# A change to a kernel

A Trainium2 kernel in raw Bass. Each change is traced through the code before it is run; then its result is given, and at the end why.

## The inputs

From the reference program:

~~~python
D_MODEL = 1024
BATCH = 1
SEQ = 1024
DEPTH = 2
DEC_BATCH = 8
DEC_SEQ = 8
PAST_LEN = 2048
PAGE_SIZE = 128
DIFF_HEADS = 4
DIFF_HEAD_DIM = 64
DIFF_QK_DIM = 2 * DIFF_HEAD_DIM
DIFF_V_DIM = 2 * DIFF_HEAD_DIM
DIFF_WIDTH = DIFF_HEADS * DIFF_V_DIM
CONV_WIDTH = 512
CONV_K = 3
EVEN_IN = 4 * DIFF_HEADS * DIFF_HEAD_DIM + 2 * DIFF_WIDTH + 4 * CONV_WIDTH
EVEN_MIX = DIFF_WIDTH + CONV_WIDTH
GLA_HEADS = 4
GLA_DK = 128
GLA_DV = 256
GLA_KEY_WIDTH = GLA_HEADS * GLA_DK
GLA_WIDTH = GLA_HEADS * GLA_DV
GLA_RANK = 16
GLA_TAU = 16.0
GLA_CHUNK = 64
ODD_IN = 2 * GLA_KEY_WIDTH + 2 * GLA_WIDTH + GLA_RANK
QBLOCK = 128
N_EVEN = (DEPTH + 1) // 2
N_ODD = DEPTH // 2
EPS = 1e-5
NEG = -1e30
kernel_name = 'hybrid_diffattn_shortconv_gla_step'
_drawn_inputs = setup_inputs
def setup_inputs(seed: int = 0) -> dict:
    key = jax.random.key(seed)
    ks = jax.random.split(key, 20)
    f32 = jnp.float32
    n_pages = PAST_LEN // PAGE_SIZE
    n_used = DEC_BATCH * n_pages
    n_phys = n_used + max(n_used // 4, 1)
    def nrm(k, shape, s):
        return jax.random.normal(k, shape, f32) * s
    page_table = jax.random.permutation(ks[6], n_phys)[:n_used].reshape(DEC_BATCH, n_pages).astype(jnp.int32)
    return {
        'x_prompt': nrm(ks[0], (BATCH, SEQ, D_MODEL), 1.0),
        'x_sample': nrm(ks[1], (DEC_BATCH, DEC_SEQ, D_MODEL), 1.0),
        'cache_k': nrm(ks[2], (N_EVEN, n_phys, PAGE_SIZE, DIFF_HEADS, DIFF_QK_DIM), 1.0),
        'cache_v': nrm(ks[3], (N_EVEN, n_phys, PAGE_SIZE, DIFF_HEADS, DIFF_V_DIM), 1.0),
        'state_conv': nrm(ks[4], (N_EVEN, DEC_BATCH, CONV_K - 1, CONV_WIDTH), 1.0),
        'state_gla': nrm(ks[5], (N_ODD, DEC_BATCH, GLA_HEADS, GLA_DK, GLA_DV), 1.0),
        'page_table': page_table,
        'norm_w': 1.0 + nrm(ks[7], (DEPTH, D_MODEL), 0.01),
        'norm_f': 1.0 + nrm(ks[8], (D_MODEL,), 0.01),
        'w_in_even': nrm(ks[9], (N_EVEN, D_MODEL, EVEN_IN), D_MODEL ** -0.5),
        'w_out_even': nrm(ks[10], (N_EVEN, EVEN_MIX, D_MODEL), EVEN_MIX ** -0.5),
        'diff_lambda': nrm(ks[11], (N_EVEN, 4, DIFF_HEAD_DIM), 0.1),
        'diff_subln_w': 1.0 + nrm(ks[12], (N_EVEN, DIFF_V_DIM), 0.01),
        'conv_w': nrm(ks[13], (N_EVEN, CONV_K, CONV_WIDTH), CONV_K ** -0.5),
        'w_in_odd': nrm(ks[14], (N_ODD, D_MODEL, ODD_IN), D_MODEL ** -0.5),
        'w_gate_up': nrm(ks[15], (N_ODD, GLA_RANK, GLA_KEY_WIDTH), GLA_RANK ** -0.5),
        'b_gate': nrm(ks[16], (N_ODD, GLA_KEY_WIDTH), 0.1),
        'gla_norm_w': 1.0 + nrm(ks[17], (N_ODD, GLA_DV), 0.01),
        'w_out_odd': nrm(ks[18], (N_ODD, GLA_WIDTH, D_MODEL), GLA_WIDTH ** -0.5),
    }
def setup_inputs(seed=0):
    import zlib
    import numpy as np
    out = dict(_drawn_inputs(seed))
    spreads = {}
    factors = {'norm_w': 2.794, 'norm_f': 5.97, 'diff_subln_w': 8.0, 'gla_norm_w': 8.0}
    for name, (base, spread) in spreads.items():
        noise = np.random.default_rng([zlib.crc32(name.encode()), seed]).standard_normal(out[name].shape)
        drawn = base * np.exp(spread * noise) if base else spread * noise
        out[name] = __import__('jax').numpy.asarray(drawn.astype(out[name].dtype))
    for name, factor in factors.items():
        out[name] = (out[name] * factor).astype(out[name].dtype)
    return out
~~~

## The kernel

This version passes the check below. Parts that the changes do not touch are left out, as marked.

~~~python
import math
from contextlib import ExitStack
import concourse.bass as bass
from concourse import mybir
F32 = mybir.dt.float32
F32R = mybir.dt.float32r
BF16 = mybir.dt.bfloat16
I32 = mybir.dt.int32
ACT = mybir.ActivationFunctionType
ALU = mybir.AluOpType
AX = mybir.AxisListType.X
ds = bass.ds
P = 128
EPS = 1e-5
NEG = -1e30
class Chain:
    def __init__(self, eng, sem):
        self.eng, self.sem, self.base, self.k = eng, sem, 0, 0
    def link(self, ins):
        ins.then_inc(self.sem, 1)
        self.k += 1
        self.eng.wait_ge(self.sem, self.base + self.k)
    def enter(self, i, per, first=0):
        self.start = self.base + self.k
        self.base, self.k, self.per = i * per + (self.start - first * per), 0, per
    def leave(self, trips):
        assert self.k == self.per, (self.k, self.per)
        self.base, self.k = self.start + trips * self.per, 0
def build_step(nc, a, o, scr):
    D = a["norm_w"].shape[1]
    SEQ = a["x_prompt"].shape[1]
    DB, DS = a["x_sample"].shape[:2]
    NS = DB * DS
    TOK = SEQ + NS
    NT = SEQ // P
    KT = D // P
# ... lines 37 to 41 left out
    DV = a["state_gla"].shape[4]
    GH = a["state_gla"].shape[2]
    CW = a["conv_w"].shape[2]
    CH = 256
# ... lines 46 to 52 stand in the diff
    HALVES = [64, 32, 16, 8, 4, 2, 1]
    assert P == PAGE and NS == 64 and HW == 512 and D == 1024 and GH == H == 4
    NQ = H * 2 * DS
    QB = NQ + 2 * DS
# ... lines 57 to 63 stand in the diff
    with top:
        def sem(n):
            return top.enter_context(nc.semaphore(n))
        def sb(n, shape, dt=F32, where=top):
            return where.enter_context(nc.sbuf_tensor(n, shape, dt))
# ... lines 69 to 73 left out
        decay_m = sb("decay_m", [P, 11, P])
# ... lines 75 to 89 left out
        xh = sb("xh", [P, KT, TOK], F32R, pj)
        xl = sb("xl", [P, KT, TOK], F32R, pj)
        wraw = sb("wraw", [P, 2, KT, CH], F32, pj)
        wh = sb("wh", [P, 2, KT, CH], F32R, pj)
        wl = sb("wl", [P, 2, KT, CH], F32R, pj)
        stage = sb("stage", [P, 2, TOK], F32, pj)
# ... lines 96 to 143 left out
        gl = ExitStack()
        woh = sb("woh", [P, KT, D], F32R, gl)
        wol = sb("wol", [P, KT, D], F32R, gl)
# ... lines 147 to 156 stand in the diff
        ks = sb("ks", [P, GH, P], F32, gl)
        kst = sb("kst", [P, GH * P], F32, gl)
        xlev = sb("xlev", [P, 2, GH, P], F32, gl)
        aT = sb("aT", [P, GH, P], F32, gl)
        v_tok = sb("v_tok", [P, GH * DV], F32, gl)
# ... lines 162 to 172 stand in the diff
        y_o = v_m
        mt = free[:, 3 * GH * DV:4 * GH * DV].rearrange("p (m t) -> p m t", t=P)
        ps = top.enter_context(nc.psum_tensor("ps", [P, 8, 512], F32))
        phase_end = sem("phase_end")
        passed_pe, passed_dve, passed_pool = sem("passed_pe"), sem("passed_dve"), sem("passed_pool")
# ... lines 178 to 188 left out
        def rd(t):
            return t.bitcast(F32)
        def wait_apart(eng, passed, *waits):
            for q, n in waits:
                eng.wait_ge(q, n)
            eng.sem_inc(passed, 1)
# ... lines 195 to 209 left out
        norms = [Norm(0), Norm(1)]
        projs = [Proj(0), Proj(1)]
# ... lines 212 to 252 left out
        ge_ready = sem("ge_ready")
# ... lines 254 to 266 left out
        up_in = sem("up_in")
# ... lines 268 to 277 stand in the diff
        vT_ready = sem("vT_ready")
# ... lines 279 to 285 stand in the diff
        ks_ready = sem("ks_ready")
# ... lines 287 to 295 left out
        m_mixed = sem("m_mixed")
# ... lines 297 to 312 left out
        w1_v = a["w_in_odd"][0].rearrange("(k p) n -> p k n", p=P)
# ... lines 314 to 325 left out
        def acc(m):
            return ps[:, 3 * m:3 * m + 3, :].rearrange("p a b -> p (a b)")
        @block.sync
        def _(sp):
# ... lines 330 to 340 left out
            def stream(p, view, n):
                for s in range(2):
                    sp.dma_start(wraw[:, s], view[:, :, s * CH:(s + 1) * CH]).then_inc(p.raw_in[s], 16)
                with sp.Fori(1, n // 2) as j:
                    for s in range(2):
                        sp.wait_ge(p.lo, 2 * j + s - 1)
                        sp.dma_start(wraw[:, s], view[:, :, ds((2 * j + s) * CH, CH)]).then_inc(p.raw_in[s], 16)
# ... lines 348 to 358 left out
            def key_pages(b, first):
                for s in range(4):
                    if not first:
                        sp.wait_ge(kT_ready, (PAGES + 1) * b + 4 * s + 4 - (PAGES + 1))
                    for g in range(4):
                        page = sp.value_load(pages_sb[0:1, ds(b * PAGES + 4 * s + g, 1)], min_val=0, max_val=NPHYS - 1)
                        sp.dma_start(kring[:, s, g, :], ck[ds(page, 1), :, :].rearrange("a p d -> p (a d)")).then_inc(k_page[s], 16)
# ... lines 366 to 374 left out
            for u in range(2 * H):
                sp.dma_start(branch[:, u, :], a0[12 + u if u < H else 24 + u]).then_inc(gates_in if u < H else products_in, 16)
            sp.wait_ge(norms[0].xs_ready, NT + 1)
            sp.dma_start(norm_bc[:, :], a["norm_w"][1:2, :].to_broadcast([P, D])).then_inc(norm_in, 16)
# ... lines 379 to 417 stand in the diff
                sp.dma_start(s0_b[:, b], s0v[b]).then_inc(s0_in[b], 16)
# ... lines 419 to 432 left out
        def _(pool):
            ch = Chain(pool, pool_step)
            def sel(view, pattern, base, mult, fill, op=ALU.is_ge):
                ch.link(pool.affine_select(out=view, in_=view, pattern=pattern, compare_op=op, fill=fill,
                                           base=base, channel_multiplier=mult))
# ... lines 438 to 489 left out
            for h in range(H):
# ... lines 491 to 515 left out
                for b in range(DB):
                    c0 = UP + b * (2 + DS)
# ... lines 518 to 524 left out
            def new_rows(b):
                pool.dma_start(k_new[:, :], ks_b[ds(b, 1), :, :].rearrange("a s d -> (a s) d")).then_inc(new_in, 16)
                pool.dma_start(v_new[:, :], vs_b[ds(b, 1), :, :].rearrange("a s d -> (a s) d")).then_inc(new_in, 16)
# ... lines 528 to 540 left out
            pool.wait_ge(conv_out, 32)
# ... lines 542 to 564 stand in the diff
                else:
                    ch.link(pool.tensor_copy(e_last[:, :, 0:1], ee[:, 0, :, P - 1:P]))
# ... lines 567 to 586 stand in the diff
        def _(act):
# ... lines 588 to 592 left out
            def norm_high(n):
                def high(t, slot, c0, n0):
                    for q in range(2):
                        act.wait_ge(n.T_ready, 2 * t + q + 1)
                        src = ps[:, 2 * slot + q, :].rearrange("p (k i) -> p k i", i=P)[:, :, P - n0:P]
                        act.activation(xh[:, 4 * q:4 * q + 4, ds(c0, n0)], src, ACT.Copy).then_inc(n.hi, 1)
# ... lines 599 to 602 left out
            def norm_stats(n):
                for t in range(NT + 1):
                    if n is norms[0] and t in (0, 4):
                        act.wait_ge(x_in[t // 4], 16 if t == 0 else 32)
                        if t == 4:
# ... lines 608 to 618 stand in the diff
                        return
                    for m in range(2):
                        u = 4 * j + 2 * s + m
                        if gate:
                            act.wait_ge(p.acc_ready, u + 1)
                            act.wait_ge(p.acc_used, u)
# ... lines 625 to 667 stand in the diff
                    act.wait_ge(kv_T, 18 * h + n + 1)
                    act.activation(dst, ps[:, 4 + n % 2, 0:width], ACT.Copy).then_inc(sem_, 1)
                act.wait_ge(kv_out, 64 * h)
                act.wait_ge(o_ready, NT * h)
                for n in range(6):
                    row, t0 = (k_row, v_row)[n // 3], 4 * (n % 3)
# ... lines 674 to 739 left out
            for h in range(H):
# ... lines 741 to 745 left out
                act.activation(xh[:, H + h, :], branch[:, H + h, :], ACT.Copy).then_inc(br_hi, 1)
# ... lines 747 to 749 left out
                act.activation(xh[:, h, :], att_g[:, h % 2, :], ACT.Copy).then_inc(mix_hi, 1)
            barrier(act, 3)
            high_parts(po, D // CH, None, NT + 1)
# ... lines 753 to 775 stand in the diff
                    act.wait_ge(e_ready, 9 * c + l + 1)
# ... lines 777 to 782 left out
                    act.activation(ee[:, l % 2, :, :].rearrange("p h i -> p (h i)"), ps[:, (1 + l) % 2, :],
                                   ACT.Exp, scale=1.0 / 16).then_inc(e_exp, 1)
            def gated(c):
                act.wait_ge(m_mixed, c + 1)
                act.wait_ge(y_ready, 2 * c)
                act.activation(mh[:, :, :], mt[:, :, :], ACT.Copy).then_inc(mh_ready, 1)
# ... lines 789 to 815 left out
            front(0, 0, 0, 9)
# ... lines 817 to 823 stand in the diff
            body(NT - 1, 1, NT // 2 - 1)
# ... lines 825 to 830 left out
        def _(v):
            ch = Chain(v, dve_step)
            def normalize(n, ready):
                def scale(t, s):
# ... lines 835 to 841 left out
                def low(t, slot, c0, n0):
                    for q in range(2):
                        v.wait_ge(n.hi, 2 * t + q + 1)
                        src = ps[:, 2 * slot + q, :].rearrange("p (k i) -> p k i", i=P)[:, :, P - n0:P]
                        v.tensor_tensor(xl[:, 4 * q:4 * q + 4, ds(c0, n0)], src, rd(xh[:, 4 * q:4 * q + 4, ds(c0, n0)]),
                                        ALU.subtract).then_inc(n.lo, 1)
# ... lines 848 to 851 left out
                with v.Fori(0, NT // 2 - 1) as j:
                    for s in range(2):
                        low(2 * j + s, s, (2 * j + s) * P, P)
                        scale(2 * j + s + 2, s)
                low(NT - 2, 0, (NT - 2) * P, P)
# ... lines 857 to 889 stand in the diff
            v.tensor_reduce(lam_s[:, 0:2], lam_pr, AX, ALU.add).then_inc(lam_ready, 1)
# ... lines 891 to 895 left out
            ch.link(v.tensor_scalar(vec[:, 12:13], vec[:, 12:13], 1.0 - LAM0, None, ALU.mult))
# ... lines 897 to 903 stand in the diff
                v.wait_ge(att_in, 80 * h + 80)
                for w in range(2):
                    r = slice(w * DH, (w + 1) * DH)
                    ch.link(v.tensor_copy(q_pair[r, :, ds(h, 1), w * DS:(w + 1) * DS].rearrange("p b a s -> p b (a s)"),
                                          q_in[r, SEQ:TOK].rearrange("p (b s) -> p b s", s=DS)))
                for i in range(NT):
# ... lines 910 to 914 left out
                    v.tensor_scalar(st[:, 2:4], st[:, 0:2], -SC, None, ALU.mult).then_inc(m_ready, 1)
# ... lines 916 to 986 left out
            for h in range(H):
# ... lines 988 to 991 left out
                v.tensor_tensor(att_g[:, h % 2, :], att_g[:, h % 2, :], branch[:, h, :], ALU.mult).then_inc(mixed, 1)
# ... lines 993 to 998 left out
            v.sem_inc(po.acc_used, 1)
            with v.Fori(0, D // CH // 2) as j:
                for s in range(2):
                    for t in range(NT + 1):
                        n = (NT + 1) * s + t
                        r = slice(0, P) if t < NT else slice(64, P)
                        v.wait_ge(po.acc_ready, 2 * (NT + 1) * j + n + 1)
                        x = x1[r, t, ds((2 * j + s) * CH, CH)]
# ... lines 1007 to 1015 stand in the diff
                    out = mt.rearrange("p (h d) i -> p h d i", d=2)[:, :, d, :]
# ... lines 1017 to 1033 stand in the diff
                for w, m0 in ((0, GH), (1, 0)):
                    src = qk_c[:, s, m0:m0 + GH, :].rearrange("p h (n two r) -> p (h n) two r", two=2, r=hf)
# ... lines 1036 to 1044 left out
            def low(c):
                v.wait_ge(mh_ready, c + 1)
                v.wait_ge(y_ready, 2 * c)
                v.tensor_tensor(ml[:, :, :], mt, rd(mh[:, :, :]), ALU.subtract).then_inc(ml_ready, 1)
# ... lines 1049 to 1053 left out
            def out_norm(c, t):
                v.wait_ge(y_rstd, c + 1)
                v.scalar_tensor_tensor(out=y_o[:, :], in0=x1[:, ds(t, 1), :].rearrange("p a d -> p (a d)"), scalar=rstd[:, 0:1],
                                       in1=norm_bc[:, :], op0=ALU.mult, op1=ALU.mult).then_inc(y_norm, 1)
            def levels(c, s, halves, after_first=None):
                L = len(halves)
                first = HALVES.index(halves[0])
                v.wait_ge(g_zero, 2 if isinstance(c, int) and c == NT else 1)
# ... lines 1062 to 1066 left out
            def state(c):
                v.wait_ge(sd_ready, c + 1)
                for h in range(GH):
                    v.scalar_tensor_tensor(out=st_g[:, h, :], in0=st_g[:, h, :], scalar=e_last[:, h, 0:1],
# ... lines 1071 to 1078 stand in the diff
                residual(c - 1, c - 1, slice(0, P))
# ... lines 1080 to 1086 stand in the diff
            levels(0, 0, HALVES)
            state(0)
# ... lines 1089 to 1098 left out
            for b in range(DB):
# ... lines 1100 to 1105 left out
                v.tensor_scalar(v_m, v_tok[:, :], decay_m[:, 9, i:i + 1], None, ALU.mult).then_inc(vm_ready, 1)
                v.wait_ge(sdb_ready, b + 1)
                for h in range(GH):
                    ins = v.scalar_tensor_tensor(out=s0_b[:, b % 2, h, :], in0=s0_b[:, b % 2, h, :], scalar=e_last[:, h, b:b + 1],
# ... lines 1110 to 1116 stand in the diff
            barrier(v, 6)
        @block.tensor
        def _(pe):
            def transposes(n):
                def tile(t, s):
                    pe.wait_ge(n.xs_ready, t + 1)
                    if not (isinstance(t, int) and t < 2):
                        pe.wait_ge(n.lo, 2 * t - 2)
# ... lines 1125 to 1134 left out
            def split_product(out, lh, ll, rh, rl, k, last):
# ... lines 1136 to 1165 stand in the diff
            pe.wait_ge(st_in, 16)
            for j in range(4):
# ... lines 1168 to 1174 stand in the diff
                def bank_free(n):
# ... lines 1176 to 1181 left out
                for n in range(6):
                    src, t0 = (k_in, v_in)[n // 3], 4 * (n % 3)
                    bank_free(n)
                    for t in range(t0, min(t0 + 4, NT + 1)):
                        c0 = t * P if t < NT else TOK - P
# ... lines 1187 to 1312 left out
            with pe.Fori(0, D // CH // 2) as j:
                for s in range(2):
                    pe.wait_ge(po.lo, 2 * j + s + 1)
                    for t in range(NT + 1):
                        n = (NT + 1) * s + t
                        pe.wait_ge(po.acc_used, 2 * (NT + 1) * j + max(n - 5, 0) + 1)
                        c0 = t * P if t < NT else TOK - P
                        for k in range(KT):
                            ins = split_product(ps[:, n % 6, 0:CH], xh[:, k, c0:c0 + P], xl[:, k, c0:c0 + P],
                                                wh[:, s, k, :], wl[:, s, k, :], k, k == KT - 1)
# ... lines 1323 to 1345 stand in the diff
                for n in range(2):
                    for k in range(KT):
# ... lines 1348 to 1366 left out
            def middle(c, s, L):
# ... lines 1368 to 1376 stand in the diff
                for h in range(GH):
# ... lines 1378 to 1381 left out
                if not (isinstance(c, int) and c == 0):
                    pe.wait_ge(m_mixed, c)
# ... lines 1384 to 1426 left out
                ins.then_inc(r_ready, 1)
            def chunk(c, s, use, L=7):
# ... lines 1429 to 1435 stand in the diff
                if isinstance(c, int) and c == NT:
                    out_sample(c)
# ... lines 1438 to 1444 stand in the diff
            with pe.Fori(0, NT // 2 - 1) as j:
                chunk(2 * j + 1, 1, j)
# ... lines 1447 to 1454 left out
def kernel(**inputs):
# ... lines 1456 to 1465 left out
    B, T, D = inputs['x_prompt'].shape
    b, t, _ = inputs['x_sample'].shape
    L, _, _, H, K = inputs['cache_k'].shape
    V = inputs['cache_v'].shape[4]
    _, _, C1, CW = inputs['state_conv'].shape
    LO, _, GH, GK, GV = inputs['state_gla'].shape
    shapes = {
# ... lines 1473 to 1476 left out
        'gla_prompt': (LO, B, GH, GK, GV), 'gla_sample': (LO, b, GH, GK, GV),
# ... lines 1478 to 1484 stand in the diff
~~~

## The check

Each version is built for the chip and then run in the instruction-level simulator with its race detector on. The run must end, and the outputs must be finite and agree with the reference within bounds. A version can fail by a data race, a semaphore race, a deadlock, NaN or inf, wrong values, a read of memory that it has not written, or a refusal by the build. The simulator fills memory that was never written with NaN and refuses most reads of bytes that still belong to an earlier tile. The race detector takes semaphore waits and drains, with what follows from them, as order. Queue order serves between TensorE's matmuls and transposes, except in the row-tile case below; on another engine it does not order a compute instruction's write after an earlier compute instruction's read, whatever the distance. It also counts as data races, when nothing orders them, two engines on one PSUM bank and 32-partition quadrant, reads included; two matmuls from different row tiles of one tiling mode into one bank and quadrant; and two Pool instructions in which different Q7 cores both read or both write the same 16 partitions, the cores being counted from each operand's start partition. A wait on an engine's compute instruction covers its earlier compute instructions. Most reads of SBUF or PSUM bytes last written under another tensor's name are refused, padding included.

## Change 1, to the kernel above

~~~diff
--- before.py
+++ after.py
@@ -46,7 +46,7 @@
     NCH0 = a["w_in_even"].shape[2] // CH
     NCH1 = (a["w_in_odd"].shape[2] - 16) // CH
     ODD = a["w_in_odd"].shape[2]
-    GATES = (3, NCH0 // 2 - 1)
+    GATES = [(3, NCH0 // 2 - 1), (4, 5)]
     SC = DH ** -0.5
     LAM0 = 0.8 - 0.6 * math.exp(0.0)
     QK_SC = float(P) ** -0.5
@@ -57,7 +57,8 @@
     UP = 2 + SEQ
     UW = UP + DB * (2 + DS) - 2
     TS = [(0, 512), (512, 1024), (1024, TOK)]
-    act0, act1 = scr
+    act0, act1, log_a = scr
+    la_d = log_a.rearrange("(t p) n -> t p n", p=P)
     a0 = act0.rearrange("(m p) t -> m p t", p=P)
     a1 = act1.rearrange("(m p) t -> m p t", p=P)
     top = ExitStack()
@@ -147,10 +148,7 @@
         qk_c = sb("qk_c", [P, 2, 2 * GH, P], F32, gl)
         v_c = sb("v_c", [P, 2, 2 * GH, P], F32, gl)
         g_c = sb("g_c", [P, 2, 2 * GH, P], F32, gl)
-        lr_c = sb("lr_c", [17, 2, P], F32, gl)
-        w_up = sb("w_up", [17, GH * P], F32, gl)
-        zt = sb("zt", [P, GH * P], F32, gl)
-        la = sb("la", [P, GH * P], F32, gl)
+        la = sb("la", [P, 2, GH * P], F32, gl)
         ee = sb("ee", [P, 2, GH, P], F32, gl)
         e_last = sb("e_last", [P, GH, DB], F32, gl)
         qb = sb("qb", [P, GH, P], F32, gl)
@@ -162,11 +160,14 @@
         st_g = sb("st_g", [P, GH, DV], F32, gl)
         sq1 = sb("sq1", [P, 2, GH, P], F32, gl)
         rs1 = sb("rs1", [P, GH * P], F32, gl)
-        sg = sb("sg", [P, 2 * GH, P], F32, gl)
         mh = sb("mh", [P, 2 * GH, P], F32R, gl)
         ml = sb("ml", [P, 2 * GH, P], F32R, gl)
         gl.close()
         free = attT[:, :, :].rearrange("p h t -> p (h t)")
+        lr_all = free[0:17, 0:TOK]
+        w_up = free[0:17, TOK:TOK + GH * P]
+        zt = free[:, TOK + GH * P:TOK + 3 * GH * P].rearrange("p (s n) -> p s n", s=2)
+        la_w = free[:, TOK + 3 * GH * P:TOK + 5 * GH * P].rearrange("p (s n) -> p s n", s=2)
         s0_b = free[:, 0:2 * GH * DV].rearrange("p (s h v) -> p s h v", s=2, h=GH)
         wo_raw = free[:, 0:2 * KT * P].rearrange("p (s k n) -> p s k n", s=2, k=KT)
         v_m = free[:, 2 * GH * DV:3 * GH * DV]
@@ -268,10 +269,13 @@
         g_in = [sem(f"g_in{s}") for s in range(2)]
         g_zero = sem("g_zero")
         g_ones = sem("g_ones")
-        ge_gla = sem("ge_gla")
-        sg_one = sem("sg_one")
-        sg_rec = sem("sg_rec")
-        sg_ready = sem("sg_ready")
+        lr_w = sem("lr_w")
+        lr_hi = sem("lr_hi")
+        lr_lo = sem("lr_lo")
+        lr_acc = sem("lr_acc")
+        lr_used = sem("lr_used")
+        lr_in = sem("lr_in")
+        la_out = sem("la_out")
         z_ready = sem("z_ready")
         z_abs = sem("z_abs")
         la_ready = sem("la_ready")
@@ -279,7 +283,6 @@
         v_ready = sem("v_ready")
         e_ready = sem("e_ready")
         e_exp = sem("e_exp")
-        q_scaled = sem("q_scaled")
         x_ready = sem("x_ready")
         a_ready = sem("a_ready")
         a_used = sem("a_used")
@@ -379,39 +382,63 @@
             barrier(sp, 3)
             stream(po, wo0_v, D // CH)
             barrier(sp, 4)
-            stream(projs[1], w1_v, NCH1)
-            sp.wait_ge(projs[1].lo, NCH1 - 1)
-            sp.dma_start(wraw[:, 0, :, 0:P], w1_v[:, :, ODD - P:ODD]).then_inc(projs[1].raw_in[0], 16)
+            sp.dma_start(wraw[:, 1, :, 0:P], w1_v[:, :, ODD - P:ODD]).then_inc(lr_w, 16)
+            sp.dma_start(w_up[0:16, :], a["w_gate_up"][0]).then_inc(up_in, 16)
+            sp.dma_start(w_up[16:17, :], a["b_gate"]).then_inc(up_in, 16)
+            def weights(c):
+                if c == 1:
+                    sp.wait_ge(lr_lo, 1)
+                if c >= 2:
+                    sp.wait_ge(projs[1].lo, c - 1)
+                sp.dma_start(wraw[:, c % 2], w1_v[:, :, c * CH:(c + 1) * CH]).then_inc(projs[1].raw_in[c % 2], 16)
+            def log_decay_store(t):
+                sp.wait_ge(la_ready, t + 1)
+                sp.dma_start(la_d[t], la_w[:, t % 2, :]).then_inc(la_out, 16)
+            for c in range(4):
+                weights(c)
+                if c == 1:
+                    sp.wait_ge(lr_used, 1)
+                    sp.wait_ge(g_ones, 1)
+                    sp.dma_start(lr_all[0:16, :], stage[P - 16:P, 1, :]).then_inc(lr_in, 16)
+            log_decay_store(0)
+            log_decay_store(1)
+            weights(4)
+            for t in range(2, 6):
+                log_decay_store(t)
+            weights(5)
+            for t in range(6, NT + 1):
+                log_decay_store(t)
+            with sp.Fori(3, NCH1 // 2) as j:
+                for s in range(2):
+                    sp.wait_ge(projs[1].lo, 2 * j + s - 1)
+                    sp.dma_start(wraw[:, s], w1_v[:, :, ds((2 * j + s) * CH, CH)]).then_inc(projs[1].raw_in[s], 16)
             sp.wait_ge(norms[1].xs_ready, NT + 1)
             sp.dma_start(norm_bc[:, :], a["norm_f"].rearrange("(a d) -> a d", a=1).to_broadcast([P, D])).then_inc(norm_in, 16)
             barrier(sp, 5)
-            def chunk_loads(s, lo, t0, n):
+            def chunk_loads(s, lo, t, t0, n):
                 for dst, m in ((qk_c, 0), (v_c, 2 * GH), (g_c, 4 * GH)):
                     sp.dma_start(dst[:, s, :, lo:P], a1[m:m + 2 * GH, :, ds(t0, n)].rearrange("m p t -> p m t")).then_inc(g_in[s], 16)
-                sp.dma_start(lr_c[0:16, s, lo:P], act1[25 * P - 16:25 * P, ds(t0, n)]).then_inc(g_in[s], 16)
+                sp.dma_start(la[:, s, :], la_d[ds(t, 1), :, :].rearrange("a p n -> p (a n)")).then_inc(g_in[s], 16)
             def y_store(c):
                 sp.wait_ge(y_norm, c + 1)
                 if isinstance(c, int) and c == NT:
                     sp.dma_start(ys_o, y_o[P - NS:P, :]).then_inc(y_out, 16)
                 else:
                     sp.dma_start(yp_o[ds(c, 1), :, :].rearrange("a p d -> p (a d)"), y_o[:, :]).then_inc(y_out, 16)
-            sp.dma_start(w_up[0:16, :], a["w_gate_up"][0]).then_inc(up_in, 16)
-            sp.dma_start(w_up[16:17, :], a["b_gate"]).then_inc(up_in, 16)
-            sp.wait_ge(g_ones, 1)
-            chunk_loads(0, 0, 0, P)
+            chunk_loads(0, 0, 0, 0, P)
             for n in range(2):
                 sp.dma_start(wo_raw[:, n], wo1_v[:, :, n * P:(n + 1) * P]).then_inc(wo_in[n], 16)
-            chunk_loads(1, 0, P, P)
+            chunk_loads(1, 0, 1, P, P)
             for n in range(2, D // P):
                 sp.wait_ge(wo_lo, n - 1)
                 sp.dma_start(wo_raw[:, n % 2], wo1_v[:, :, n * P:(n + 1) * P]).then_inc(wo_in[n % 2], 16)
             with sp.Fori(0, NT // 2 - 1) as j:
                 for s in range(2):
                     sp.wait_ge(m_mixed, 2 * j + s + 1)
-                    chunk_loads(s, 0, (2 * j + s + 2) * P, P)
+                    chunk_loads(s, 0, 2 * j + s + 2, (2 * j + s + 2) * P, P)
                     y_store(2 * j + s)
             sp.wait_ge(m_mixed, NT - 1)
-            chunk_loads(0, P - NS, SEQ, NS)
+            chunk_loads(0, P - NS, NT, SEQ, NS)
             s0v = a["state_gla"][0].rearrange("b h k v -> b k h v")
             s0o = o["gla_sample"][0].rearrange("b h k v -> b k h v")
             for b in range(2):
@@ -542,23 +569,19 @@
             barrier(pool, 3)
             low_parts(po, D // CH)
             barrier(pool, 4)
+            pool.memset(lr_all, 1.0).then_inc(g_ones, 1)
+            pool.wait_ge(lr_hi, 1)
+            pool.tensor_tensor(wl[:, 1, :, 0:P], wraw[:, 1, :, 0:P], rd(wh[:, 1, :, 0:P]), ALU.subtract).then_inc(lr_lo, 1)
             low_parts(projs[1], NCH1)
-            pool.wait_ge(projs[1].hi, NCH1 + 1)
-            pool.tensor_tensor(wl[:, 0, :, 0:P], wraw[:, 0, :, 0:P], rd(wh[:, 0, :, 0:P]), ALU.subtract).then_inc(projs[1].lo, 1)
             barrier(pool, 5)
-            pool.memset(lr_c[:, :, :], 1.0).then_inc(g_ones, 1)
             ch.link(pool.memset(st_g[:, :, :], 0.0))
             pool.memset(aT[:, :, :], 0.0).then_inc(g_zero, 1)
             for n in range(D // P):
                 pool.wait_ge(wo_hi, n + 1)
                 pool.tensor_tensor(wol[:, :, n * P:(n + 1) * P], wo_raw[:, n % 2],
                                    rd(woh[:, :, n * P:(n + 1) * P]), ALU.subtract).then_inc(wo_lo, 1)
-            def chunk(c, s, t0, use):
-                wait_apart(pool, passed_pool, (g_in[s], 64 * (use + 1)))
-                pool.tensor_scalar(qk_c[:, s, 0:GH, :], qk_c[:, s, 0:GH, :], QK_SC, None, ALU.mult).then_inc(q_scaled, 1)
-                wait_apart(pool, passed_pool, (ge_gla, c + 1))
-                pool.tensor_scalar(sg[:, :, :], sg[:, :, :], 1.0, None, ALU.add).then_inc(sg_one, 1)
-                wait_apart(pool, passed_pool, (e_exp, 9 * c + 1), (q_scaled, c + 1),
+            def chunk(c, s):
+                wait_apart(pool, passed_pool, (e_exp, 9 * c + 1),
                            *([] if isinstance(c, int) and c == 0 else [(st_ready, GH * c)]))
                 if isinstance(c, int) and c == NT:
                     ch.link(pool.tensor_copy(e_last[:, :, :], ee[:, 0, :, P - NS + DS - 1:P:DS]))
@@ -567,20 +590,18 @@
                 pool.tensor_tensor(qb[:, :, :], qk_c[:, s, 0:GH, :], ee[:, 0, :, :], ALU.mult).then_inc(qb_ready, 1)
                 pool.wait_ge(e_exp, 9 * c + 2)
                 pool.tensor_tensor(ks[:, :, :], qk_c[:, s, GH:2 * GH, :], ee[:, 1, :, :], ALU.mult).then_inc(ks_ready, 1)
-                pool.wait_ge(sg_rec, c + 1)
-                pool.tensor_tensor(sg[:, :, :], sg[:, :, :], g_c[:, s, :, :], ALU.mult).then_inc(sg_ready, 1)
-            chunk(0, 0, 0, 0)
+            chunk(0, 0)
             with pool.Fori(0, NT // 2 - 1) as j:
                 ch.enter(j, 2)
-                chunk(2 * j + 1, 1, 0, j)
-                chunk(2 * j + 2, 0, 0, j + 1)
+                chunk(2 * j + 1, 1)
+                chunk(2 * j + 2, 0)
             ch.leave(NT // 2 - 1)
-            chunk(NT - 1, 1, 0, NT // 2 - 1)
+            chunk(NT - 1, 1)
             pool.wait_ge(st_ready, GH * NT)
             pool.dma_start(o["gla_prompt"][0, 0].rearrange("h k v -> k h v"), st_g[:, :, :]).then_inc(gp_out, 16)
             pool.wait_ge(oT_ready, NT)
             pool.memset(aT[:, :, :], 0.0).then_inc(g_zero, 1)
-            chunk(NT, 0, P - NS, NT // 2)
+            chunk(NT, 0)
             pool.wait_ge(gp_out, 16)
             barrier(pool, 6)
         @block.scalar
@@ -608,11 +629,13 @@
                             act.wait_ge(pool_step, 2)
                     ch.link(act.activation(xs[:, t % 2, :], x1[:, t, :], ACT.Square, accum_out=ssq[:, t:t + 1]))
                 rsqrt(rstd[:, :], ssq[:, :], 1.0 / D, n.rstd)
-            def high_parts(p, n, view, base, after=0, gates=()):
+            def high_parts(p, n, view, base, gates=(), aside=None):
                 def hi(j, s):
                     act.wait_ge(p.raw_in[s], 16 * (j + 1))
                     if not (isinstance(j, int) and j == 0):
                         act.wait_ge(p.acc_ready, base * (2 * j + s - 1))
+                    elif aside and s == 1:
+                        act.wait_ge(lr_acc, 1)
                     act.activation(wh[:, s], wraw[:, s], ACT.Copy).then_inc(p.hi, 1)
                 def store(j, s, gate=False):
                     if view is None:
@@ -625,43 +648,45 @@
                             act.activation(gate_e, acc(m)[:, 0:TOK], ACT.Exp, scale=-1.0).then_inc(ge_ready, 1)
                         act.wait_ge(p.acc_used, u + 1)
                         act.dma_start(view[ds(u, 1), :, :].rearrange("a p t -> p (a t)"), stage[:, m]).then_inc(p.stored[m], 16)
-                def pair(j, last_gate=False, gate=False):
+                def pair(j):
+                    fixed = isinstance(j, int)
                     hi(j, 0)
-                    store(j - 1, 1, last_gate)
+                    store(j - 1, 1, fixed and j - 1 in gates)
                     hi(j, 1)
-                    store(j, 0, gate)
+                    store(j, 0, fixed and j in gates)
                 hi(0, 0)
                 hi(0, 1)
                 store(0, 0)
                 start = 1
+                if aside:
+                    aside(0, 2)
+                    hi(1, 0)
+                    aside(2, 4)
+                    store(0, 1)
+                    aside(4, 6)
+                    hi(1, 1)
+                    aside(6, 8)
+                    store(1, 0)
+                    aside(8, 9)
+                    start = 2
                 for g in (*gates, n // 2):
                     if start < g:
                         with act.Fori(start, g) as j:
                             pair(j)
-                    start = g
-                    if g < n // 2:
-                        pair(g, False, True)
-                        start = g + 1
-                        if start < n // 2:
-                            pair(start, True, False)
-                            start += 1
-                if after:
-                    act.wait_ge(p.raw_in[0], 16 * (n // 2 + 1))
-                    act.wait_ge(p.acc_ready, base * (n - 1))
-                    act.activation(wh[:, 0, :, 0:P], wraw[:, 0, :, 0:P], ACT.Copy).then_inc(p.hi, 1)
+                    start = max(start, g)
+                    while start < n // 2 and (start in gates or start - 1 in gates):
+                        pair(start)
+                        start += 1
                 store(n // 2 - 1, 1, n // 2 - 1 in gates)
-                if after:
-                    act.wait_ge(p.acc_used, 2 * n + 1)
-                    act.dma_start(view[2 * n], stage[:, 0]).then_inc(p.stored[0], 16)
                 if view is not None:
-                    act.wait_ge(p.stored[0], 16 * (n + after))
+                    act.wait_ge(p.stored[0], 16 * n)
                     act.wait_ge(p.stored[1], 16 * n)
             act.wait_ge(vec_in, 64)
             act.wait_ge(lam_ready, 1)
             act.activation(lam_s[:, 0:2], lam_s[:, 0:2], ACT.Exp).then_inc(lam_exp, 1)
             norm_stats(norms[0])
             norm_high(norms[0])
-            high_parts(projs[0], NCH0, a0, 2, gates=GATES)
+            high_parts(projs[0], NCH0, a0, 2, gates=GATES[0])
             barrier(act, 0)
             def head(h):
                 def group(n, dst, width, sem_):
@@ -753,23 +778,26 @@
             barrier(act, 4)
             norm_stats(norms[1])
             norm_high(norms[1])
-            high_parts(projs[1], NCH1, a1, 2, 1)
+            def log_sums(t0, t1):
+                for t in range(t0, t1):
+                    act.wait_ge(z_ready, t + 1)
+                    if t >= 2:
+                        act.wait_ge(la_ready, t - 1)
+                    z = zt[:, t % 2, :]
+                    ch.link(act.activation(z, ps[:, 6 + t % 2, :], ACT.Abs))
+                    ch.link(act.activation(z, z, ACT.Exp, scale=-1.0))
+                    act.activation(z, z, ACT.Ln, bias=1.0).then_inc(z_abs, 1)
+            act.wait_ge(lr_w, 16)
+            act.activation(wh[:, 1, :, 0:P], wraw[:, 1, :, 0:P], ACT.Copy).then_inc(lr_hi, 1)
+            high_parts(projs[1], NCH1, a1, 2, GATES[1], log_sums)
             barrier(act, 5)
             for n in range(D // P):
                 act.wait_ge(wo_in[n % 2], 16 * (n // 2 + 1))
                 act.activation(woh[:, :, n * P:(n + 1) * P], wo_raw[:, n % 2], ACT.Copy).then_inc(wo_hi, 1)
             def front(c, s, use, levels):
-                act.wait_ge(z_ready, c + 1)
-                ch.link(act.activation(zt[:, :], ps[:, 0, :], ACT.Abs))
-                ch.link(act.activation(zt[:, :], zt[:, :], ACT.Exp, scale=-1.0))
-                act.activation(zt[:, :], zt[:, :], ACT.Ln, bias=1.0).then_inc(z_abs, 1)
                 for n in range(2):
                     act.wait_ge(vT_ready, 2 * c + n + 1)
                     act.activation(v_tok[:, n * 512:(n + 1) * 512], ps[:, 2 + n, :], ACT.Copy).then_inc(v_ready, 1)
-                act.wait_ge(g_in[s], 64 * (use + 1))
-                if not (isinstance(c, int) and c == 0):
-                    act.wait_ge(m_mixed, c)
-                act.activation(sg[:, :, :], g_c[:, s, :, :], ACT.Exp, scale=-1.0).then_inc(ge_gla, 1)
                 exps(c, 0, 2)
             def exps(c, l0, l1):
                 for l in range(l0, l1):
@@ -817,7 +845,7 @@
             exps(0, 2, 9)
             back(0)
             with act.Fori(0, NT // 2 - 1) as j:
-                ch.enter(j, 2 * 5)
+                ch.enter(j, 2 * 3)
                 body(2 * j + 1, 1, j)
                 body(2 * j + 2, 0, j + 1)
             ch.leave(NT // 2 - 1)
@@ -857,33 +885,44 @@
                 scale(NT, 0)
                 low(NT - 1, 1, (NT - 1) * P, P)
                 low(NT, 0, SEQ, NS)
-            def units_out(p, n, after=0, gates=()):
-                def unit(j, s, m, gate=False):
+            def units_out(p, n, gates, aside=None):
+                def unit(j, s, m):
+                    fixed = isinstance(j, int)
                     v.wait_ge(p.acc_ready, 4 * j + 2 * s + m + 1)
-                    if not (isinstance(j, int) and j == 0 and s == 0):
+                    if not (fixed and j == 0 and s == 0):
                         v.wait_ge(p.stored[m], 16 * (2 * j + s))
-                    if gate:
-                        v.wait_ge(ge_ready, 4 * gates.index(j) + 2 * s + m + 1)
+                    elif aside and m == 1:
+                        v.wait_ge(lr_in, 16)
+                    if fixed and j in gates:
+                        v.wait_ge(ge_ready, 4 * (gates.index(j) + (len(GATES[0]) if aside else 0)) + 2 * s + m + 1)
                         ch.link(v.tensor_scalar(gate_e, gate_e, 1.0, None, ALU.add))
                         ch.link(v.reciprocal(gate_e, gate_e))
                         v.tensor_tensor(stage[:, m], acc(m)[:, 0:TOK], gate_e, ALU.mult).then_inc(p.acc_used, 1)
+                    elif aside and fixed and j == 0:
+                        v.tensor_scalar(stage[:, m], acc(m)[:, 0:TOK], QK_SC, None, ALU.mult).then_inc(p.acc_used, 1)
                     else:
                         v.tensor_copy(stage[:, m], acc(m)[:, 0:TOK]).then_inc(p.acc_used, 1)
-                def pair(j, gate=False):
+                def pair(j):
                     for s in range(2):
                         for m in range(2):
-                            unit(j, s, m, gate)
-                pair(0)
-                start = 1
+                            unit(j, s, m)
+                if aside:
+                    for u in range(8):
+                        unit(u // 4, u // 2 % 2, u % 2)
+                        if 1 <= u <= 5:
+                            aside(2 * u - 2)
+                            if u < 5:
+                                aside(2 * u - 1)
+                else:
+                    pair(0)
+                start = 2 if aside else 1
                 for g in (*gates, n // 2):
                     if start < g:
                         with v.Fori(start, g) as j:
                             pair(j)
                     if g < n // 2:
-                        pair(g, True)
+                        pair(g)
                     start = g + 1
-                if after:
-                    unit(n // 2, 0, 0)
             v.wait_ge(vec_in, 64)
             lp = lam_in.rearrange("p (a b) d -> p a b d", b=2)
             ch.link(v.tensor_tensor(lam_pr, lp[:, :, 0, :], lp[:, :, 1, :], ALU.mult))
@@ -897,7 +936,7 @@
             v.wait_ge(stT_ready, 1)
             v.tensor_copy(st_T[:, :, :], ps[:, 6, 0:8 * DB].rearrange("p (j r) -> p j r", r=2 * DB)).then_inc(stT_rows, 1)
             normalize(norms[0], 16)
-            units_out(projs[0], NCH0, gates=GATES)
+            units_out(projs[0], NCH0, GATES[0])
             barrier(v, 0)
             v.wait_ge(qp_zero, 1)
             def head(h):
@@ -1007,9 +1046,17 @@
                         v.tensor_tensor(x, ps[r, n % 6, 0:CH], x, ALU.add).then_inc(po.acc_used, 1)
             barrier(v, 4)
             normalize(norms[1], 32)
-            units_out(projs[1], NCH1, 1)
+            v.wait_ge(lr_acc, 1)
+            v.tensor_copy(stage[:, 1], acc(1)[:, 0:TOK]).then_inc(lr_used, 1)
+            def log_decay(t):
+                v.wait_ge(z_abs, t + 1)
+                if t >= 2:
+                    v.wait_ge(la_out, 16 * (t - 1))
+                v.scalar_tensor_tensor(out=la_w[:, t % 2, :], in0=ps[:, 6 + t % 2, :], scalar=0.0, in1=zt[:, t % 2, :],
+                                       op0=ALU.min, op1=ALU.subtract).then_inc(la_ready, 1)
+            units_out(projs[1], NCH1, GATES[1], log_decay)
             barrier(v, 5)
-            def gate(c):
+            def gate(c, s):
                 v.wait_ge(rs1_ready, c + 1)
                 v.wait_ge(mh_ready, c)
                 for d in range(2):
@@ -1017,17 +1064,9 @@
                     ch.link(v.scalar_tensor_tensor(out=out, in0=ps[:, 6 + d, :].rearrange("p (h i) -> p h i", i=P),
                                                    scalar=vec[:, 13 + d:14 + d], in1=rs1[:, :].rearrange("p (h i) -> p h i", i=P),
                                                    op0=ALU.mult, op1=ALU.mult))
-                v.wait_ge(sg_ready, c + 1)
-                v.tensor_tensor(mt, mt, sg[:, :, :], ALU.mult).then_inc(m_mixed, 1)
-            def log_decay(c):
-                v.wait_ge(z_abs, c + 1)
-                v.scalar_tensor_tensor(out=la[:, :], in0=ps[:, 0, :], scalar=0.0, in1=zt[:, :],
-                                       op0=ALU.min, op1=ALU.subtract).then_inc(la_ready, 1)
-                v.wait_ge(sg_one, c + 1)
-                v.reciprocal(sg[:, :, :], sg[:, :, :]).then_inc(sg_rec, 1)
+                v.tensor_tensor(mt, mt, g_c[:, s, :, :], ALU.mult).then_inc(m_mixed, 1)
             def level(c, s, i, hf):
                 v.wait_ge(e_exp, 9 * c + i + 3)
-                v.wait_ge(q_scaled, c + 1)
                 v.wait_ge(a_ready, 8 * c + max(i - 1, 0))
                 e = ee[:, i % 2, :, :].rearrange("p h (n two r) -> p (h n) two r", two=2, r=hf)
                 x = xlev[:, i % 2, :, :].rearrange("p h (n two r) -> p (h n) two r", two=2, r=hf)
@@ -1071,8 +1110,7 @@
                                            in1=ps[:, 2 + h // 2, (h % 2) * DV:(h % 2 + 1) * DV],
                                            op0=ALU.mult, op1=ALU.add).then_inc(st_ready, 1)
             def body(c, s, halves):
-                gate(c - 1)
-                log_decay(c)
+                gate(c - 1, 1 - s)
                 low(c - 1)
                 level(c, s, 0, halves[0])
                 level(c, s, 1, halves[1])
@@ -1080,7 +1118,6 @@
                 levels(c, s, halves)
                 out_norm(c - 1, c - 1)
             v.wait_ge(norm_in, 48)
-            log_decay(0)
             v.wait_ge(g_zero, 1)
             level(0, 0, 0, HALVES[0])
             level(0, 0, 1, HALVES[1])
@@ -1110,7 +1147,7 @@
                                                  in1=ps[:, 2 + h // 2, (h % 2) * DV:(h % 2 + 1) * DV],
                                                  op0=ALU.mult, op1=ALU.add)
                 ins.then_inc(s0_new, 1)
-            gate(NT)
+            gate(NT, 0)
             low(NT)
             residual(NT, NT, slice(64, P))
             out_norm(NT, NT)
@@ -1136,30 +1173,39 @@
                 pe.matmul(out, lh, rh, start=(k == 0), stop=False)
                 pe.matmul(out, lh, rl, start=False, stop=False)
                 return pe.matmul(out, ll, rh, start=False, stop=last)
-            def project(p, n, norm, after=0):
+            def unit_products(s, m, mm):
+                for k in range(KT):
+                    w = (slice(None), s, k, slice(m * P, (m + 1) * P))
+                    for wt, xt in ((wh, xh), (wh, xl), (wl, xh)):
+                        for c0, c1 in TS:
+                            ins = pe.matmul(acc(mm)[:, c0:c1], wt[w], xt[:, k, c0:c1],
+                                            start=(k == 0 and wt is wh and xt is xh),
+                                            stop=(k == KT - 1 and wt is wl))
+                return ins
+            def project(p, n, aside=None):
                 def unit(j, s, m):
+                    if m == 0:
+                        pe.wait_ge(p.lo, 2 * j + s + 1)
                     if not (isinstance(j, int) and j == 0 and s == 0):
                         pe.wait_ge(p.acc_used, 4 * j + 2 * s + m - 1)
-                    for k in range(KT):
-                        w = (slice(None), s, k, slice(m * P, (m + 1) * P))
-                        for wt, xt in ((wh, xh), (wh, xl), (wl, xh)):
-                            for c0, c1 in TS:
-                                ins = pe.matmul(acc(m)[:, c0:c1], wt[w], xt[:, k, c0:c1],
-                                                start=(k == 0 and wt is wh and xt is xh),
-                                                stop=(k == KT - 1 and wt is wl))
-                    ins.then_inc(p.acc_ready, 1)
+                    elif aside and m == 1:
+                        pe.wait_ge(lr_used, 1)
+                    unit_products(s, m, m).then_inc(p.acc_ready, 1)
                 def pair(j):
                     for s in range(2):
-                        pe.wait_ge(p.lo, 2 * j + s + 1)
                         for m in range(2):
                             unit(j, s, m)
-                pe.wait_ge(norm.lo, 2 * (NT + 1))
-                pair(0)
-                with pe.Fori(1, n // 2) as j:
+                if aside:
+                    for u in range(8):
+                        unit(u // 4, u // 2 % 2, u % 2)
+                        if 1 <= u <= 5:
+                            aside(2 * u - 2)
+                            if u < 5:
+                                aside(2 * u - 1)
+                else:
+                    pair(0)
+                with pe.Fori(2 if aside else 1, n // 2) as j:
                     pair(j)
-                if after:
-                    pe.wait_ge(p.lo, n + 1)
-                    unit(n // 2, 0, 0)
             pe.wait_ge(pool_step, 5)
             pe.wait_ge(vec_in, 64)
             pe.transpose(ps[:, 7, 0:15], vec_rows[:, :], ident[0:15, 0:15]).then_inc(vecT_ready, 1)
@@ -1168,7 +1214,8 @@
                 ins = pe.transpose(ps[:, 6, j * 2 * DB:(j + 1) * 2 * DB], st_rows[:, j * P:(j + 1) * P], ident[0:2 * DB, 0:2 * DB])
             ins.then_inc(stT_ready, 1)
             transposes(norms[0])
-            project(projs[0], NCH0, norms[0])
+            pe.wait_ge(norms[0].lo, 2 * (NT + 1))
+            project(projs[0], NCH0)
             barrier(pe, 0)
             def head(h):
                 pe.wait_ge(att_in, 80 * h + 80)
@@ -1323,23 +1370,30 @@
                         ins.then_inc(po.acc_ready, 1)
             barrier(pe, 4)
             transposes(norms[1])
-            project(projs[1], NCH1, norms[1], 1)
+            pe.wait_ge(norms[1].lo, 2 * (NT + 1))
+            pe.wait_ge(lr_lo, 1)
+            unit_products(1, 0, 1).then_inc(lr_acc, 1)
+            def decay_logits(t):
+                pe.wait_ge(lr_in, 16)
+                pe.wait_ge(up_in, 32)
+                if t >= 2:
+                    pe.wait_ge(la_ready, t - 1)
+                c0 = t * P if t < NT else TOK - P
+                pe.matmul(ps[:, 6 + t % 2, :], lr_all[:, c0:c0 + P], w_up, start=True, stop=True).then_inc(z_ready, 1)
+            project(projs[1], NCH1, decay_logits)
             barrier(pe, 5)
             def front(c, s, use):
                 pe.wait_ge(g_in[s], 64 * (use + 1))
-                pe.wait_ge(e_exp, 9 * c)
-                pe.matmul(ps[:, 0, :], lr_c[:, s, :], w_up[:, :], start=True, stop=True).then_inc(z_ready, 1)
                 if not (isinstance(c, int) and c == 0):
                     pe.wait_ge(st_ready, GH * c)
                 for n in range(2):
                     for m in range(4):
                         ins = pe.transpose(ps[:, 2 + n, m * P:(m + 1) * P], v_c[:, s, 4 * n + m, :], ident[:, :])
                     ins.then_inc(vT_ready, 1)
-                pe.wait_ge(la_ready, c + 1)
-            def decay(c, l, mat):
+            def decay(c, s, l, mat):
                 pe.wait_ge(e_exp, 9 * c + max(l - 1, 0))
                 for h in range(GH):
-                    ins = pe.matmul(ps[:, (1 + l) % 2, h * P:(h + 1) * P], la[:, h * P:(h + 1) * P], decay_m[:, mat, :], start=True, stop=True)
+                    ins = pe.matmul(ps[:, (1 + l) % 2, h * P:(h + 1) * P], la[:, s, h * P:(h + 1) * P], decay_m[:, mat, :], start=True, stop=True)
                 ins.then_inc(e_ready, 1)
             def out_proj(c):
                 pe.wait_ge(ml_ready, c + 1)
@@ -1368,9 +1422,8 @@
                 m = mats(L)
                 for i in range(L):
                     if i + 4 < L + 2:
-                        decay(c, i + 4, m[i + 4])
+                        decay(c, s, i + 4, m[i + 4])
                     pair_products(c, s, i, False)
-                pe.wait_ge(q_scaled, c + 1)
                 pair_products(c, s, L, True)
                 pe.wait_ge(ks_ready, c + 1)
                 pe.wait_ge(v_ready, 2 * c + 2)
@@ -1429,7 +1482,7 @@
                 m = mats(L)
                 front(c, s, use)
                 for l in range(4):
-                    decay(c, l, m[l])
+                    decay(c, s, l, m[l])
                 if not (isinstance(c, int) and c == 0):
                     out_proj(c - 1)
                 middle(c, s, L)
@@ -1438,7 +1491,6 @@
                 else:
                     out_prompt(c)
                 row_sums(c)
-            pe.wait_ge(up_in, 32)
             pe.wait_ge(g_zero, 1)
             chunk(0, 0, 0)
             pe.wait_ge(wo_lo, D // P)
@@ -1478,7 +1530,8 @@
     }
     f32 = _mybir.dt.float32
     o = {n: nc.dram_tensor(f"out_{n}", s, f32, kind="ExternalOutput").ap() for n, s in shapes.items()}
-    scr = [nc.dram_tensor(f"act{l}", (m * 128, T + b * t), f32, kind="Internal").ap() for l, m in ((0, 32), (1, 25))]
+    scr = [nc.dram_tensor(f"act{l}", (m * 128, T + b * t), f32, kind="Internal").ap() for l, m in ((0, 32), (1, 24))]
+    scr.append(nc.dram_tensor("log_a", (T + 128, GH * GK), f32, kind="Internal").ap())
     build_step(nc, a, o, scr)
     r = _run(nc, [arrays], core_ids=[0])
     return tuple(r.results[0][f"out_{n}"] for n in shapes)
~~~

### Trace

1. The diff, hunk by hunk.
- `GATES` becomes one tuple per projection, `(3, NCH0//2-1)` and `(4, 5)`.
- A third scratch `log_a` (1152 rows x 512) appears, and `act1` shrinks to 24 tiles.
- `la` becomes `[P, 2, 512]`. `lr_c` and `sg` go. `lr_all`, `w_up`, `zt` and `la_w` become views of `free`.
- Semaphores `lr_w, lr_hi, lr_lo, lr_acc, lr_used, lr_in, la_out` are added, and `ge_gla, sg_*, q_scaled` go.
- SP loads the last 128 columns first, then weights, then nine stores of `la_w`; `chunk_loads` reads `la_d`.
- Pool moves the `lr_all` memset and the low part early, and drops the q scale and gate work.
- ACT, DVE and PE gain an `aside` per tile in projection 1, on PSUM banks 6 and 7.
- The last phase loses its log-decay and sigmoid; `ch.enter` goes from 10 to 6.

2. Sizes: TOK=1088, NT=8, NCH1=(3088-16)/256=12. In `free`, `lr_all` is 0:1088, `w_up` 1088:1600, `zt` 1600:2624 and `la_w` 2624:3648. The old `mt` already reaches 4096, so they fit without overlapping. The nine tiles of `la_d` are 1152 rows, which is T+128.

3. Are the low-rank rows right? Columns 2960..3087 give 128 outputs, the last 16 of them the rank: `stage[P-16:P, 1, :]` goes to `lr_all[0:16]`. Row 16 keeps the 1.0 of the memset, and SP waits `g_ones` and `lr_used` before that copy. `w_up` has its own bytes and `up_in` 32. The matmul has K=17 and N=512, one bank. For t=8, c0=960, so samples lie on rows 64..127 as before.

4. Is slot 1 of `wraw/wh/wl` reused safely? `weights(1)` waits `lr_lo`, which follows `lr_hi`, so both readers of `wraw` are done. `hi(0,1)` waits `lr_acc`, so PE has finished with `wh` and `wl`. PE `unit(0,0,1)` waits `lr_used` before rewriting banks 3..5, and DVE `unit(0,0,1)` waits `lr_in` before rewriting `stage[:,1]`. Closed by those waits. The body of `low_parts` is left out.

5. Does the `pair` sequence cover everything once? For projection 1: `store(0,0)`, `store(0,1)`, `store(1,0)`, then `Fori(2,4)` begins with `store(1,1)`. `pair(4)` stores (3,1) plain and (4,0) gated; `pair(5)` stores (4,1) and (5,0); the tail stores (5,1) gated. For projection 0: Fori(1,3), pairs 3 and 4, Fori(5,7), pair 7, tail gated. `ge_ready` has 8 increments from projection 0; DVE at j=4 waits 4*(0+2)+1=9. It agrees.

6. Do values agree? Units 0..3 are q, scaled by `QK_SC`; 16..23 are g, stored as g/(1+exp(-g)). `gate(c-1, 1-s)` reads the slot of chunk c-1, and `gate(NT, 0)` slot 0. Four loads per chunk still give 64 on `g_in[s]`. `front` lost two links, and two bodies make 4, so 10-4=6.

7. Can the asides deadlock? After u=1, PE issues t=0,1; ACT does `aside(0,2)` after `store(0,0)`; DVE makes `la_ready` 2. SP, past `weights(3)` (lo>=2), stores 0 and 1, then `weights(4)` waits lo>=3, fed by `hi(1,0)`, which precedes `aside(2,4)`. DVE t=4 needs `la_out` 48, from store 2 behind `weights(4)`: satisfied. Store 5 precedes `weights(5)` (lo>=4), fed by `hi(1,1)`, which comes after `aside(4,6)` and before `aside(6,8)`. DVE t=7 needs 96 (stores 0..5); t=8 needs 112 (store 6, after `weights(5)`). No cycle.

8. Banks 6 and 7: PE t waits `la_ready` t-1, after the DVE read of t-2. ACT reads after `z_ready`, DVE after `z_abs`. The same chain frees `zt`. In the last phase `decay` waits `9 * c + max(l - 1, 0)`, which replaces the removed `e_exp` wait. Closed.

9. Now `la_w`, two slots: `v.wait_ge(la_out, 16 * (t - 1))` before writing slot t%2, and `sp.dma_start(la_d[t], la_w[:, t % 2, :]).then_inc(la_out, 16)`. Can two stores be in flight on this one semaphore? DVE runs t=0 and t=1 with no `la_out` wait, so `la_ready` reaches 2. SP issues store 0 on 1 and store 1 on 2, with no completion wait between. Then t=2 waits `la_out >= 16`, intending store 0. Store 1 can supply part or all of that 16. The Trainium skill, on why a DMA increments by 16, says that two DMAs in flight on one semaphore can fill each other's count and asks for one semaphore per in-flight slot. Issue order on SP does not make the completions ordered.

10. Does another wait separate them? `la_out` is a new name, and its only wait is that DVE line. The first wait after store 0 that depends on its completion is the t=2 one itself. At t=3 the wait is 32 while store 2 may already be out; at t=8 it is 112 while store 7 may be out. So the wait is ambiguous from its first use to its last. If it passes early, DVE overwrites slot 0 while store 0 still reads it, which would be the data-race face of the same fault.

11. Are the last two stores ever awaited? The highest `la_out` wait is 112, while nine stores make 144. `la_d[7]` and `la_d[8]` are read later by `chunk_loads`, and `mt` and `y_o` overwrite `la_w` columns. ACT waits `stored` itself before barrier 5; the barrier's body is left out, but the new name `la_out` cannot be in it. The DMA page of the Trainium skill says that the same queue does not order a read after an earlier DMA's write. So no wait on `la_out` covers these two stores before barrier 5; whether another wait does is left open here.

12. Ranking: the intermediate `la_out` wait at t=2 comes first, a wait that increments of either store can meet; the open point on stores 7 and 8 comes later. Shapes, values and the slot chain of `wraw` hold. The forecast is a semaphore race at `la_out`, with a plain data race as the nearest alternative; a checker that counted completions on one queue as ordered would let it pass.

Verdict before the run: it fails with a semaphore race (chance of passing: 17 in 100).

### Result

The version failed with a semaphore race.

~~~text
SemaphoreRace: DVE (I-4641) waits for semaphore $218 la_out >= 16, which can be met by SP (I-759) (incremented it to 16) and also by SP (I-761) (incremented it to 32): on hardware the wait may pass after either.
~~~

## Trying a fix

Step 9 found this: DVE's `la_out >= 16` at t=2 can be met by the store of tile 0 or tile 1. Each `la_w` slot needs its own semaphore, which counts only that slot's stores. Step 11's last stores, which no `la_out` wait covers, get full counts, 80 and 64, before barrier 5.

~~~diff
--- before.py
+++ after.py
@@ -276,5 +276,5 @@
         lr_used = sem("lr_used")
         lr_in = sem("lr_in")
-        la_out = sem("la_out")
+        la_out = [sem(f"la_out{s}") for s in range(2)]
         z_ready = sem("z_ready")
         z_abs = sem("z_abs")
@@ -394,5 +394,5 @@
             def log_decay_store(t):
                 sp.wait_ge(la_ready, t + 1)
-                sp.dma_start(la_d[t], la_w[:, t % 2, :]).then_inc(la_out, 16)
+                sp.dma_start(la_d[t], la_w[:, t % 2, :]).then_inc(la_out[t % 2], 16)
             for c in range(4):
                 weights(c)
@@ -415,4 +415,6 @@
             sp.wait_ge(norms[1].xs_ready, NT + 1)
             sp.dma_start(norm_bc[:, :], a["norm_f"].rearrange("(a d) -> a d", a=1).to_broadcast([P, D])).then_inc(norm_in, 16)
+            sp.wait_ge(la_out[0], 16 * (NT // 2 + 1))
+            sp.wait_ge(la_out[1], 16 * (NT // 2))
             barrier(sp, 5)
             def chunk_loads(s, lo, t, t0, n):
@@ -1052,5 +1054,5 @@
                 v.wait_ge(z_abs, t + 1)
                 if t >= 2:
-                    v.wait_ge(la_out, 16 * (t - 1))
+                    v.wait_ge(la_out[t % 2], 16 * (t // 2))
                 v.scalar_tensor_tensor(out=la_w[:, t % 2, :], in0=ps[:, 6 + t % 2, :], scalar=0.0, in1=zt[:, t % 2, :],
                                        op0=ALU.min, op1=ALU.subtract).then_inc(la_ready, 1)
~~~

At tile t, `16 * (t // 2)` counts exactly the earlier stores from slot t % 2. The next store on that semaphore needs `la_ready` t+1, which DVE gives only after the wait, so it cannot stand in. The final waits cover five and four stores before `la_d` and `free` are reused. No cycle is added, since all nine stores are issued earlier. One more semaphore is a small risk; a second fault behind left-out lines is the larger one. Chance of passing: 85 in 100.

The patched version passed the check.

The run confirms that the fault of step 9 is closed as far as the check sees, though the patched version was not run on a chip. The patch cures the race: each `la_w` slot now counts its own stores. The waits for 80 and 64 were not tested alone, so the run does not prove that they are needed. The double buffering and the rest of the change stay, and the printed lines show no other place to mend.

## Why change 1 failed

The rule comes from the DMA page of the Trainium skill: when two DMAs in flight share one semaphore, increments of the later one can fill a count meant for the earlier one. Here the increments of store 1 are ordered neither after the wait for 16 nor after those of store 0, which that wait means to count. Before the change DVE wrote `la` in SBUF and PE read it there, so no store had to finish before a rewrite.

The kernel could go wrong on a chip (not run): DVE could overwrite `la_w` while store 0 still reads it.

The trace in hindsight. The forecast was right. Step 9 decided it, by asking whether two stores share `la_out` while both are in flight.

Recounted: the waits run from 16 at t=2 to 112 at t=8, against nine stores making 144; `la_w` ends at column 3648; the gate wait at j=4 is 9 after 8 earlier increments.

Step 4 leaves the body of `low_parts` open, and step 11 rests partly on the unprinted barrier. The open point in step 11, that no `la_out` wait covers stores 7 and 8, was not reported by the run as a fault; in the patched version SP waits for 80 and 64 before barrier 5.

To carry over. When a wait is meant for one of several DMAs that increment one semaphore, check whether a DMA that the wait does not count can be in flight with one that it does. If so, give each in-flight slot its own semaphore, or wait for the count of all the DMAs issued. A shared semaphore is sound where the wait covers every DMA that can be in flight on it. Check also that a wait covers the last stores before their data is read back or their buffer reused.
